# A change to a kernel

A Trainium2 kernel in Tile. Each change is traced through the code before it is run; then its result is given, and at the end why.

## The inputs

From the reference program:

~~~python
D_MODEL = 1024
BATCH = 1
SEQ = 512
DEPTH = 2
LRU_WIDTH = D_MODEL
LRU_BLOCKS = 16
LRU_BLOCK = LRU_WIDTH // LRU_BLOCKS
LRU_C = 8.0
CONV_WIDTH = 4
RET_HEADS = 4
RET_QK_DIM = D_MODEL // RET_HEADS
RET_V_DIM = D_MODEL // RET_HEADS
RET_CHUNK = 128
ROPE_BASE = 10000.0
EVEN_IN = 2 * LRU_WIDTH + RET_HEADS * (2 * RET_QK_DIM + 2 * RET_V_DIM)
EVEN_MIX = LRU_WIDTH + RET_HEADS * RET_V_DIM
SSM_INNER = 2 * D_MODEL
SSM_HEAD_DIM = 64
SSM_HEADS = SSM_INNER // SSM_HEAD_DIM
SSM_GROUPS = 4
SSM_STATE = 128
SSM_CHUNK = 128
SSM_CONV_DIM = SSM_INNER + 2 * SSM_GROUPS * SSM_STATE
SSM_IN = SSM_INNER + SSM_CONV_DIM + SSM_HEADS
PEER_HEADS = 8
PEER_KEYS = 128
PEER_EXPERTS = PEER_KEYS * PEER_KEYS
PEER_TOPK = 16
PEER_KEY_DIM = 128
PEER_TOKEN_BLOCK = 128
EPS = 1e-6
N_EVEN = (DEPTH + 1) // 2
N_ODD = DEPTH // 2
kernel_name = 'hybrid_lru_retention_ssd_peer'
~~~

The reference program's inputs, by name, type and shape:

~~~text
x: float32 [1, 512, 1024]
mix_norm: float32 [2, 1024]
ffn_norm: float32 [2, 1024]
final_norm: float32 [1024]
even_w_in: float32 [1, 1024, 6144]
lru_conv_w: float32 [1, 4, 1024]
lru_conv_b: float32 [1, 1024]
lru_w_a: float32 [1, 16, 64, 64]
lru_b_a: float32 [1, 1024]
lru_w_i: float32 [1, 16, 64, 64]
lru_b_i: float32 [1, 1024]
lru_lambda: float32 [1, 1024]
even_w_out: float32 [1, 2048, 1024]
ssm_w_in: float32 [1, 1024, 5152]
ssm_conv_w: float32 [1, 4, 3072]
ssm_conv_b: float32 [1, 3072]
ssm_dt_bias: float32 [1, 32]
ssm_a_log: float32 [1, 32]
ssm_d: float32 [1, 32]
ssm_norm: float32 [1, 2048]
ssm_w_out: float32 [1, 2048, 1024]
peer_w_q: float32 [2, 1024, 1024]
peer_sub_keys: float32 [2, 8, 2, 128, 64]
peer_u: float32 [2, 16384, 1024]
peer_v: float32 [2, 16384, 1024]
~~~

## The kernel

This version passes the check below. Parts that the changes do not touch are left out, as marked.

~~~python
# ... lines 1 to 3 stand in the diff
import concourse.bacc as bacc
import concourse.bass as bass
import concourse.tile as tile
from concourse import mybir
from concourse.bass_utils import run_bass_kernel_spmd
from concourse.masks import make_identity
F32 = mybir.dt.float32
BF = mybir.dt.bfloat16
I32 = mybir.dt.int32
U32 = mybir.dt.uint32
AF = mybir.ActivationFunctionType
OP = mybir.AluOpType
AX = mybir.AxisListType
PSUM = bass.MemoryType.PSUM
T = 512
NT = 4
D = 1024
KD = 8
EPS = 1e-6
HEADS = 8
TOPK = 16
NS = HEADS * TOPK
CAND = [16, 8, 5, 4, 3, 2, 2, 2, 1, 1, 1, 1, 1, 1, 1, 1]
NCAND = sum(CAND)
CAND8 = [8, 4, 2, 2, 1, 1, 1, 1]
NC8 = sum(CAND8)
NG = 1
# ... lines 31 to 39 stand in the diff
    nc.scalar.activation(hi, src, AF.Copy)
    return (lo_eng or nc.vector).tensor_tensor(lo, src, hi, op=OP.subtract)
def mm3(nc, out, pairs, start=True, stop=True):
    n = len(pairs)
    for i, ((ah, al), (bh, bl)) in enumerate(pairs):
        nc.tensor.matmul(out, ah, bh, start=start and i == 0, stop=False)
        nc.tensor.matmul(out, ah, bl, start=False, stop=False)
        nc.tensor.matmul(out, al, bh, start=False, stop=stop and i == n - 1)
# ... lines 48 to 54 stand in the diff
        nc = self.nc
        w = self.pool.tile([128, 1024], F32, tag="w32", name="w32", bufs=3)
        nc.sync.dma_start(w, self.drams.pop(0))
        hi = self.pool.tile([128, 1024], BF, tag="whi", name="whi", bufs=4)
# ... lines 59 to 65 stand in the diff
            self.emit()
        return tuple(p.rearrange("p (a b) -> p a b", a=a) for p in self.ready.pop(0))
def proj_t(nc, k, hT):
    w = k.W.next(KD)
    p = k.psum.tile([128, 512], F32, tag="mm", name="mm", bufs=3)
    mm3(nc, p, [((w[0][:, q], w[1][:, q]), (hT[0][:, q, :], hT[1][:, q, :])) for q in range(KD)])
    return p
def proj_rows(nc, k, hT):
    ps = [k.psum.tile([128, 512], F32, tag="acc", name="pr", bufs=4)[:, :256] for _ in range(NT)]
    for half in range(2):
        w = k.W.next(4)
        for i in range(NT):
            ts = slice(i * 128, (i + 1) * 128)
            mm3(nc, ps[i], [((hT[0][:, 4 * half + q, ts], hT[1][:, 4 * half + q, ts]), (w[0][:, q], w[1][:, q]))
                            for q in range(4)], start=half == 0, stop=half == 1)
    return ps
def norm_rows(nc, k, i, g, out):
    s = k.small.tile([128, 3], F32, tag="ss", name="ss", bufs=4)
    nc.scalar.activation(k.junk, k.x[i], AF.Square, accum_out=s[:, 0:1])
    nc.scalar.activation(s[:, 1:2], s[:, 0:1], AF.Sqrt, scale=1.0 / D, bias=k.eps)
    nc.vector.reciprocal(s[:, 2:3], s[:, 1:2])
    nc.vector.scalar_tensor_tensor(out, k.x[i], s[:, 2:3], g, op0=OP.mult, op1=OP.mult)
def norm_tile(nc, k, pool, i, g, hi, lo, keep=None, where=dict(tag="hrow", bufs=2)):
    h = keep
    if h is None:
        h = pool.tile([128, D], F32, name="hrow", **where)
    norm_rows(nc, k, i, g, h)
    for c in range(0, KD, 4):
        p = k.psum.tile([128, 4, 128], F32, tag="mm", name="tp", bufs=3)
        for q in range(4):
            nc.tensor.transpose(p[:, q, :], h[:, (c + q) * 128:(c + q + 1) * 128], k.ident)
        split(nc, p, hi[:, c:c + 4], lo[:, c:c + 4])
def gain(nc, pool, g_dram, where=dict(tag="gain", bufs=1)):
    g = pool.tile([128, D], F32, name="gain", **where)
    nc.sync.dma_start(g, g_dram.to_broadcast([128, D]))
    return g
def norm_all(nc, k, pool, one, g_dram):
    hi = one.tile([128, KD, T], BF, name="hhi")
    lo = one.tile([128, KD, T], BF, name="hlo")
    g = gain(nc, pool, g_dram)
    for i in range(NT):
        ts = slice(i * 128, (i + 1) * 128)
        norm_tile(nc, k, pool, i, g, hi[:, :, ts], lo[:, :, ts])
    return hi, lo
def softplus(nc, pool, x, n):
    def t(s):
        return pool.tile([128, n], F32, tag="sp" + s, name="sp" + s, bufs=1)
    e, s, s2, acc = t("e"), t("s"), t("s2"), pool.tile([128, n], F32, tag="spa", name="spa", bufs=2)
    nc.scalar.activation(e, x, AF.Abs)
    nc.scalar.activation(e, e, AF.Exp, scale=-1.0)
    nc.vector.tensor_scalar(s, e, 2.0, None, op0=OP.add)
    nc.vector.reciprocal(s, s)
    nc.vector.tensor_mul(s, s, e)
    nc.vector.tensor_mul(s2, s, s)
    nc.vector.tensor_scalar(acc, s2, 2.0 / 15, 2.0 / 13, op0=OP.mult, op1=OP.add)
    for c in (11, 9, 7, 5, 3, 1):
        nc.vector.tensor_mul(acc, acc, s2)
        nc.vector.tensor_scalar(acc, acc, 2.0 / c, None, op0=OP.add)
    nc.vector.tensor_mul(acc, acc, s)
    nc.vector.scalar_tensor_tensor(acc, x, 0.0, acc, op0=OP.max, op1=OP.add)
    return acc
def conv(nc, p, cols, out):
    nc.scalar.activation(out, p, AF.Identity, scale=cols[:, 3:4], bias=cols[:, 4:5])
    for s in (1, 2, 3):
        nc.vector.scalar_tensor_tensor(out[:, s:], p[:, :T - s], cols[:, 3 - s:4 - s], out[:, s:],
                                       op0=OP.mult, op1=OP.add)
def out_psum(k):
    return [[k.psum.tile([128, 512], F32, tag="acc", name="po", bufs=4) for _ in range(2)] for _ in range(2)]
def out_proj(nc, k, y, p, tiles, qs):
    for q in qs:
        w = k.W.next(2)
        for n, i in enumerate(tiles):
            ts = slice(i * 128, (i + 1) * 128)
            for c in range(2):
                mm3(nc, p[n][c], [((y[0][:, q, ts], y[1][:, q, ts]), (w[0][:, c], w[1][:, c]))],
                    start=q == 0, stop=q == 15)
def out_add(nc, k, p, tiles, scale=None):
    for n, i in enumerate(tiles):
        for c in range(2):
            xs = k.x[i][:, c * 512:(c + 1) * 512]
            if scale is None:
                nc.vector.tensor_add(xs, xs, p[n][c])
            else:
                nc.vector.scalar_tensor_tensor(xs, p[n][c], scale[i], xs, op0=OP.mult, op1=OP.add)
def layer0(tc, nc, k, A, mhi, mlo):
    with ExitStack() as es:
        work = es.enter_context(tc.tile_pool(name="work0", bufs=2, reuse_waits="tile"))
        one = es.enter_context(tc.tile_pool(name="one0", bufs=1, reuse_waits="tile"))
        cs = one.tile([128, 2, T], F32, name="cs")
        nc.sync.dma_start(cs, A["rope"])
        cols = one.tile([128, 8, 8], F32, name="cols")
        nc.sync.dma_start(cols, A["lru_cols"])
# ... lines 158 to 160 left out
        nc.vector.tensor_scalar(nl, cols[:, :, 7], -1.0, None, op0=OP.mult)
        sp = softplus(nc, one, nl, 8)
        sp2 = one.tile([128, 8], F32, name="sp2")
        nc.vector.tensor_scalar(sp2, sp, 2.0, None, op0=OP.mult)
        sp4 = one.tile([128, 8], F32, name="sp4")
        nc.vector.tensor_scalar(sp4, sp, -4.0, None, op0=OP.mult)
        hb = one.tile([128, 8, 2], F32, name="hb")
        nc.vector.tensor_scalar(hb, cols[:, :, 5:7], 0.5, None, op0=OP.mult)
        def tl(s, b=2):
            return work.tile([128, T], F32, tag=s, name=s, bufs=b)
        def lru(c, ga, xa):
            g = tl("g")
            g2 = tl("g2")
            nc.scalar.activation(g, ga, AF.Copy)
            nc.scalar.activation(g2, ga, AF.Square)
            nc.vector.scalar_tensor_tensor(g2, g2, 1.0 / 0.044715, g, op0=OP.add, op1=OP.mult)
            nc.scalar.activation(g2, g2, AF.Tanh, scale=0.044715 * math.sqrt(2 / math.pi))
            nc.vector.scalar_tensor_tensor(g, g2, 1.0, g, op0=OP.add, op1=OP.mult)
# ... lines 179 to 181 left out
            nc.sync.dma_start(gw, A["lru_gates"][c])
            pr = k.psum.tile([128, T], F32, tag="mm", name="mm", bufs=3)
            nc.tensor.matmul(pr, gw[:, 0, :], xc, start=True, stop=True)
            pi = k.psum.tile([128, T], F32, tag="mm", name="mm", bufs=3)
            nc.tensor.matmul(pi, gw[:, 1, :], xc, start=True, stop=True)
            tr, ti, th, ae = tl("tr", 1), tl("ti", 1), tl("th", 1), tl("ae", 1)
            nc.scalar.activation(tr, pr, AF.Tanh, scale=0.5, bias=hb[:, c, 0:1])
            nc.scalar.activation(ti, pi, AF.Tanh, scale=0.5, bias=hb[:, c, 1:2])
            nc.scalar.activation(th, tr, AF.Tanh, scale=sp2[:, c:c + 1], bias=sp2[:, c:c + 1])
            nc.scalar.activation(ae, tr, AF.Exp, scale=sp4[:, c:c + 1], bias=sp4[:, c:c + 1])
            nc.vector.scalar_tensor_tensor(xc, ti, 1.0, xc, op0=OP.add, op1=OP.mult)
            nc.vector.scalar_tensor_tensor(tr, ae, 1.0, th, op0=OP.add, op1=OP.mult)
# ... lines 194 to 212 left out
        def ret(h):
# ... lines 214 to 224 left out
                p = k.psum.tile([128, 512], F32, tag="mm", name="pS", bufs=3)[:, :n]
# ... lines 226 to 235 left out
                p = k.psum.tile([128, T], F32, tag="acc", name="py", bufs=4)
# ... lines 237 to 243 left out
            pm = k.psum.tile([128, T], F32, tag="mm", name="pm", bufs=3)
# ... lines 245 to 249 left out
            for e in range(2):
                pg = proj_t(nc, k, hT)
# ... lines 252 to 266 left out
def layer1(tc, nc, k, A, yhi, ylo):
    with ExitStack() as es:
        work = es.enter_context(tc.tile_pool(name="work1", bufs=2, reuse_waits="tile"))
        one = es.enter_context(tc.tile_pool(name="one1", bufs=1, reuse_waits="tile"))
# ... lines 271 to 291 left out
        def steps():
            s = Ctx()
            dx = one.tile([128, NT, 32], F32, name="dx")
            for i in range(NT):
                p = k.psum.tile([128, 512], F32, tag="mm", name="pd", bufs=3)[:, :32]
                ts = slice(i * 128, (i + 1) * 128)
# ... lines 298 to 303 left out
            pa = k.psum.tile([128, 512], F32, tag="mm", name="pa", bufs=3)[:, :NT * 32]
# ... lines 305 to 311 left out
        def core(g):
            xT = work.tile([128, 6, T], F32, tag="xT", name="xT", bufs=2)
            for c in range(6):
# ... lines 315 to 320 left out
                nc.vector.scalar_tensor_tensor(xT[:, c], t, 1.0, cv, op0=OP.add, op1=OP.mult)
            bch = work.tile([128, 2, T], BF, tag="bch", name="bch")
            bcl = work.tile([128, 2, T], BF, tag="bcl", name="bcl")
            split(nc, xT[:, 4:6], bch, bcl)
            sz = work.tile([128, NT, 512], F32, tag="sz", name="sz", bufs=2)
            for j in range(2):
                for i, p in enumerate(proj_rows(nc, k, hT)):
                    z = sz[:, i, j * 256:(j + 1) * 256]
                    nc.scalar.activation(z, p, AF.Tanh, scale=0.5)
                    nc.vector.scalar_tensor_tensor(z, z, 1.0, p, op0=OP.add, op1=OP.mult)
            for i in range(NT):
                chunk(g, i, xT, bch, bcl, sz)
        def chunk(g, i, xT, bch, bcl, sz):
            ts = slice(i * 128, (i + 1) * 128)
            hs = slice(g * 8, (g + 1) * 8)
            px = k.psum.tile([128, 4, 128], F32, tag="acc", name="px", bufs=4)
            for c in range(4):
                nc.tensor.transpose(px[:, c], xT[:, c, ts], k.ident)
            x = work.tile([128, 8, 64], F32, tag="xrow", name="xrow")
            nc.scalar.activation(x.rearrange("p a b -> p (a b)"), px.rearrange("p a b -> p (a b)"), AF.Copy)
            xd = work.tile([128, 8, 64], F32, tag="xd", name="xd", bufs=1)
            nc.vector.tensor_mul(xd, x, S.dt[:, i, hs, None].to_broadcast([128, 8, 64]))
            xh = work.tile([128, 8, 64], BF, tag="xh", name="xh")
            xl = work.tile([128, 8, 64], BF, tag="xl", name="xl")
            split(nc, xd, xh, xl)
            pc = k.psum.tile([128, 512], F32, tag="acc", name="pc", bufs=4)[:, :128]
            mm3(nc, pc, [((bch[:, 0, ts], bcl[:, 0, ts]), (bch[:, 1, ts], bcl[:, 1, ts]))])
            cb = work.tile([128, 128], F32, tag="cb", name="cb")
            nc.scalar.activation(cb, pc, AF.Copy)
            last = work.tile([128, 8], F32, tag="last", name="last")
            M = []
            for q in range(2):
                pq = k.psum.tile([128, 4, 128], F32, tag="mm", name="pq", bufs=3)
                nc.tensor.matmul(pq.rearrange("p a b -> p (a b)"), identb,
                                 far[:, None, :].to_broadcast([128, 4, 128]), start=True, stop=False)
                for j in range(4):
                    hh = g * 8 + q * 4 + j
                    nc.tensor.matmul(pq[:, j], S.a[:, i, hh:hh + 1].to_broadcast([128, 128]), tri,
                                     start=False, stop=j == 3)
                m = work.tile([128, 4, 128], F32, tag="m32", name="m32", bufs=1)
                for j in range(4):
                    hh = g * 8 + q * 4 + j
                    nc.scalar.activation(m[:, j], pq[:, j], AF.Exp, bias=S.na[:, i, hh:hh + 1])
                nc.vector.tensor_copy(last[:, q * 4:q * 4 + 4], pq[:, :, 127])
                nc.vector.tensor_mul(m, m, cb[:, None, :].to_broadcast([128, 4, 128]))
                mh = work.tile([128, 4, 128], BF, tag="mh", name="mh", bufs=3)
                ml = work.tile([128, 4, 128], BF, tag="ml", name="ml", bufs=3)
                split(nc, m, mh, ml)
                M.append((mh, ml))
            py = k.psum.tile([128, 8, 64], F32, tag="acc", name="py", bufs=4)
            for h in range(8):
                mh, ml = M[h // 4]
                mm3(nc, py[:, h], [((mh[:, h % 4], ml[:, h % 4]), (xh[:, h], xl[:, h]))])
            y = work.tile([128, 8, 64], F32, tag="y", name="y", bufs=1)
            nc.gpsimd.tensor_tensor(y, x, hp[:, 2, hs, None].to_broadcast([128, 8, 64]), op=OP.mult)
            nc.vector.tensor_add(y, y, py)
            if i:
                ph = work.tile([128, 8, 64], BF, tag="ph", name="ph", bufs=2)
                pl = work.tile([128, 8, 64], BF, tag="pl", name="pl", bufs=2)
                split(nc, prev[g], ph, pl)
                po = k.psum.tile([128, 8, 64], F32, tag="acc", name="po", bufs=4)
                mm3(nc, po.rearrange("p a b -> p (a b)"),
                    [((bch[:, 1, ts], bcl[:, 1, ts]),
                      (ph.rearrange("p a b -> p (a b)"), pl.rearrange("p a b -> p (a b)")))])
                yo = work.tile([128, 8, 64], F32, tag="xe", name="yo", bufs=2)
                nc.vector.tensor_mul(yo, po, S.ea[:, i, hs, None].to_broadcast([128, 8, 64]))
                nc.gpsimd.tensor_tensor(y, y, yo, op=OP.add)
            if i < NT - 1:
                pb = k.psum.tile([128, 512], F32, tag="acc", name="pb", bufs=4)[:, :128]
                nc.tensor.transpose(pb, xT[:, 4, ts], k.ident)
                bh = work.tile([128, 128], BF, tag="bh", name="bh")
                bl = work.tile([128, 128], BF, tag="bl", name="bl")
                split(nc, pb, bh, bl)
                ds = work.tile([128, 2, 8], F32, tag="ds", name="ds")
                nc.vector.tensor_add(ds[:, 0], last, S.na[:, i, hs])
                nc.scalar.activation(ds[:, 0], ds[:, 0], AF.Exp)
                xe = work.tile([128, 8, 64], F32, tag="xe", name="xe", bufs=2)
                nc.vector.tensor_mul(xe, xd, ds[:, 0, :, None].to_broadcast([128, 8, 64]))
                eh = work.tile([128, 8, 64], BF, tag="ph", name="eh", bufs=2)
                el = work.tile([128, 8, 64], BF, tag="pl", name="el", bufs=2)
                split(nc, xe, eh, el)
                pS = k.psum.tile([128, 8, 64], F32, tag="acc", name="pS", bufs=4)
                mm3(nc, pS.rearrange("p a b -> p (a b)"),
                    [((bh, bl), (eh.rearrange("p a b -> p (a b)"), el.rearrange("p a b -> p (a b)")))])
                if g not in prev:
                    st = prev[g] = work.tile([128, 8, 64], F32, tag="st", name="st")
                    nc.scalar.activation(st, pS, AF.Copy)
                else:
                    st = prev[g]
                    nc.scalar.activation(ds[:, 1], last, AF.Exp)
                    nc.vector.tensor_mul(st, st, ds[:, 1, :, None].to_broadcast([128, 8, 64]))
                    nc.vector.tensor_add(st, st, pS)
            yf = y.rearrange("p a b -> p (a b)")
            nc.vector.scalar_tensor_tensor(yf, yf, 0.5, sz[:, i], op0=OP.mult, op1=OP.mult)
            nc.scalar.activation(k.junk[:, :512], yf, AF.Square, accum_out=S.ss[:, i, g:g + 1])
            pt = k.psum.tile([128, 4, 128], F32, tag="acc", name="pt", bufs=4)
            for c in range(4):
                nc.tensor.transpose(pt[:, c], yf[:, c * 128:(c + 1) * 128], k.ident)
            for c in range(4):
                ch = 4 * g + c
                hi, lo = yhi[:, ch, ts], ylo[:, ch, ts]
                nc.scalar.activation(hi, pt[:, c], AF.Copy, scale=gn[:, ch:ch + 1])
                nc.vector.scalar_tensor_tensor(lo, pt[:, c], gn[:, ch:ch + 1], hi, op0=OP.mult, op1=OP.subtract)
        hT = norm_all(nc, k, work, one, A["mix_norm"][1:2])
        S = steps()
        for g in range(4):
            core(g)
        sc = []
        for i in range(NT):
            s = k.small.tile([128, 3], F32, tag="sst", name="sst", bufs=4)
            nc.vector.reduce_sum(s[:, 0:1], S.ss[:, i, :], axis=AX.X)
            nc.scalar.activation(s[:, 1:2], s[:, 0:1], AF.Sqrt, scale=1.0 / 2048, bias=k.eps)
            nc.vector.reciprocal(s[:, 2:3], s[:, 1:2])
            sc.append(s[:, 2:3])
    return sc
def layer(tc, nc, k, A, l):
    ut, vt = A["u"][l], A["v"][l]
    with ExitStack() as es:
        left = ExitStack()
        pr = es.enter_context(tc.tile_pool(name=f"ps_r{l}", bufs=1, space=PSUM, reuse_waits="tile"))
        k.psum = left.enter_context(tc.tile_pool(name=f"ps_m{l}", bufs=4, space=PSUM, reuse_waits="tile"))
        mix = left.enter_context(tc.tile_pool(name=f"mix{l}", bufs=1, reuse_waits="tile"))
        mhi = mix.tile([128, 16, T], BF, name="mhi")
        mlo = mix.tile([128, 16, T], BF, name="mlo")
        k.W.add([A["w0"][b] for b in range(48)] if l == 0 else [A["w1"][b] for b in range(40)])
        wo = [A[f"wo{l}"][b] for b in range(16)]
        k.W.share = 2
# ... lines 448 to 468 stand in the diff
        def dst(i):
            if i < ND:
                ts = slice(i * 128, (i + 1) * 128)
                HT[i] = hhi[:, :, ts], hlo[:, :, ts]
            else:
# ... lines 474 to 499 stand in the diff
            out_add(nc, k, p, (0, 1), scale)
# ... lines 501 to 542 stand in the diff
            o = 0
            for a in list(range(8)) + [8]:
                if a < 8:
                    n = CAND[a]
                    s1, s2 = top[:, :, 0, a:a + 1].to_broadcast([128, HEADS, n]), top[:, :, 1, :n]
                    i1, i2 = tf[:, :, 0, a:a + 1].to_broadcast([128, HEADS, n]), tf[:, :, 1, :n]
                else:
                    n = 8
                    s1, s2 = top[:, :, 0, 8:16], top[:, :, 1, 0:1].to_broadcast([128, HEADS, n])
                    i1, i2 = tf[:, :, 0, 8:16], tf[:, :, 1, 0:1].to_broadcast([128, HEADS, n])
# ... lines 553 to 567 stand in the diff
                if a < 4:
                    i1, i2 = tf[:, :, 0, a:a + 1].to_broadcast([128, HEADS, n]), tf[:, :, 1, :n]
                else:
# ... lines 571 to 593 stand in the diff
            eff = ef.rearrange("p h t -> p (h t)")
            gtf = gt.rearrange("p h t -> p (h t)")
            if i >= ND:
                idx[i] = one.tile([128, NS], I32, name=f"ix{i}")
                nc.vector.tensor_copy(idx[i], eff)
# ... lines 599 to 609 stand in the diff
            nc.tensor.transpose(pt[:, 0], e2[:, 1], k.ident)
            nc.tensor.transpose(pt[:, 1], e2[:, 0], k.ident)
# ... lines 612 to 725 stand in the diff
    with ExitStack() as es:
        const = es.enter_context(tc.tile_pool(name="const", bufs=1, reuse_waits="tile"))
        k.small = es.enter_context(tc.tile_pool(name="small", bufs=2, reuse_waits="tile"))
        k.W = Stream(nc, es.enter_context(tc.tile_pool(name="wst", bufs=1, reuse_waits="tile")))
        k.ident = const.tile([128, 128], F32, name="ident")
        make_identity(nc, k.ident)
        k.eps = const.tile([128, 1], F32, name="eps")
        nc.vector.memset(k.eps, EPS)
        k.junk = const.tile([128, D], BF, name="junk")
        k.x = []
        for i in range(NT):
            x = const.tile([128, D], F32, name=f"x{i}")
            nc.sync.dma_start(x, A["x"][i * 128:(i + 1) * 128, :])
            k.x.append(x)
        for l in range(2):
            layer(tc, nc, k, A, l)
        last = es.enter_context(tc.tile_pool(name="last", bufs=2, reuse_waits="tile"))
        g = last.tile([128, D], F32, tag="gain", name="gain", bufs=1)
        nc.sync.dma_start(g, A["final_norm"].to_broadcast([128, D]))
        for i in range(NT):
            h = last.tile([128, D], F32, tag="hrow", name="hrow", bufs=4)
            norm_rows(nc, k, i, g, h)
            nc.sync.dma_start(out[i * 128:(i + 1) * 128, :], h)
def cblocks(w):
    n = w.shape[1] // 128
    return w.reshape(KD, 128, n, 128).transpose(2, 1, 0, 3).reshape(n, 128, 1024)
def rblocks(w):
    k4, n = w.shape[0] // 512, w.shape[1] // 256
    return w.reshape(k4, 4, 128, n, 256).transpose(3, 0, 2, 1, 4).reshape(n * k4, 128, 1024)
def percol(a):
    return a.reshape(-1, 128).T
def arrays(i):
    i = {n: np.asarray(a) for n, a in i.items()}
# ... lines 759 to 765 left out
    wq, wk, wg = cblocks(w[:, 2048:3072]), cblocks(w[:, 3072:4096]), cblocks(w[:, 5120:])
    wv = rblocks(w[:, 4096:5120])
    order = []
    for g in range(4):
        s = slice(2 * g, 2 * g + 2)
        order += [np.stack([wx[s], wa[s]], axis=1).reshape(4, 128, 1024), wq[s], wk[s], wv[s], wg[s]]
# ... lines 772 to 776 left out
    for s, n in enumerate(("lru_w_a", "lru_w_i")):
# ... lines 778 to 784 left out
    for g in range(4):
        s, c = slice(g * 512, (g + 1) * 512), slice(g * 128, (g + 1) * 128)
        order += [cblocks(wx[:, s]), cblocks(wb[:, c]), cblocks(wc[:, c]), rblocks(wz[:, s])]
    d["w1"] = np.concatenate(order)
    d["w_dt"] = wdt.reshape(KD, 128, 32).transpose(1, 0, 2)
# ... lines 790 to 796 left out
    d["wq"] = np.stack([cblocks(i["peer_w_q"][l]) for l in range(2)])
    keys = np.zeros((2, 128, HEADS, 256), f)
# ... lines 799 to 801 left out
    for l in range(2):
        d[f"u{l}"], d[f"v{l}"] = i["peer_u"][l], i["peer_v"][l]
        d[f"ut{l}"] = i["peer_u"][l].reshape(KEYS, 128, KD, 128).transpose(0, 3, 2, 1).reshape(KEYS, 128, 1024)
# ... lines 805 to 814 left out
    d["cpos"] = np.concatenate([np.arange(NCAND)] + [starts[a] + np.arange(n) for a, n in enumerate(CAND8)]
                               ).astype(f).reshape(1, NCAND + NC8)
    d["iota"] = np.arange(128, dtype=f).reshape(1, 128)
    return {n: np.ascontiguousarray(a) for n, a in d.items()}
def kernel(**inputs):
    d = arrays(inputs)
    nc = bacc.Bacc("TRN2", target_bir_lowering=False, num_devices=1)
    A = {n: nc.dram_tensor(n + "_in", a.shape, mybir.dt.from_np(a.dtype), kind="ExternalInput").ap()
         for n, a in d.items()}
    for n in ("u", "v", "ut"):
        A[n] = [A[n + "0"], A[n + "1"]]
    out = nc.dram_tensor("out", (T, D), F32, kind="ExternalOutput").ap()
    with tile.TileContext(nc) as tc:
        program(tc, A, out)
    r = run_bass_kernel_spmd(nc, [{n + "_in": a for n, a in d.items()}], core_ids=[0])
    return r.results[0]["out"].reshape(1, T, D)
~~~

## The check

Each version is built for the chip and then run in the instruction-level simulator with its race detector on. The run must end, and the outputs must be finite and agree with the reference within bounds. A version can fail by a data race, a semaphore race, a deadlock, NaN or inf, wrong values, a read of memory that it has not written, or a refusal by the build. The simulator fills memory that was never written with NaN and refuses most reads of bytes that still belong to an earlier tile. Tile gives a tile its slot at its first write; tiles of one tag take their slots in the order in which the code first writes them, while other ready work may be reordered; a deadlock over slots is found when the kernel is built. The race detector takes semaphore waits and drains, with what follows from them, as order. Queue order serves between TensorE's matmuls and transposes, except in the row-tile case below; on another engine it does not order a compute instruction's write after an earlier compute instruction's read, whatever the distance. It also counts as data races, when nothing orders them, two engines on one PSUM bank and 32-partition quadrant, reads included; two matmuls from different row tiles of one tiling mode into one bank and quadrant; and two Pool instructions in which different Q7 cores both read or both write the same 16 partitions, the cores being counted from each operand's start partition. A wait on an engine's compute instruction covers its earlier compute instructions. Most reads of SBUF or PSUM bytes last written under another tensor's name are refused, padding included.

## Change 1, to the kernel above

~~~diff
--- before.py
+++ after.py
@@ -1,3 +1,4 @@
+import itertools
 import math
 from contextlib import ExitStack
 import numpy as np
@@ -31,9 +32,30 @@
 ND = NT - NG
 TD = ND * 128
 KEYS = 128
-PHASES = [22, 22, 21, 21, 21, 21]
+PHASES = [18, 22, 22, 22, 22, 22]
 MB = max(PHASES)
 GB = 16
+AHEAD = 12
+EARLY = 8
+LEAD = 6
+PACE = 1
+LATE = 8
+OUT1 = 6
+HEADS1 = 6
+UP1 = 4
+START = PHASES[0] - 1
+SPARE = MB - PHASES[0]
+FIRST = EARLY + AHEAD + SPARE
+def place(j):
+    if j < EARLY:
+        return 0
+    return 2 if EARLY + AHEAD <= j < FIRST else 1
+RUN = [0, FIRST]
+for b in range(1, KEYS):
+    kept = sum(place(j) == 1 for j in range(b, RUN[-1]))
+    RUN.append(min(KEYS, RUN[-1] + max(AHEAD + 1 - kept, 0)))
+assert RUN[-1] == KEYS and all(RUN[b + 1] > b for b in range(KEYS))
+SLACK = 10
 class Ctx:
     pass
 def split(nc, src, hi, lo, lo_eng=None):
@@ -48,7 +70,7 @@
 class Stream:
     def __init__(self, nc, pool, ahead=3):
         self.nc, self.pool, self.drams, self.ready, self.ahead = nc, pool, [], [], ahead
-        self.share, self.count = 0, 0
+        self.share, self.count, self.splits = 0, 0, []
     def add(self, drams):
         self.drams += drams
     def emit(self):
@@ -59,7 +81,7 @@
         lo = self.pool.tile([128, 1024], BF, tag="wlo", name="wlo", bufs=4)
         self.count += 1
         eng = nc.vector if self.share and self.count % self.share == 0 else nc.gpsimd
-        self.last = split(nc, w, hi, lo, eng)
+        self.splits.append(split(nc, w, hi, lo, eng))
         self.ready.append((hi, lo))
     def next(self, a):
         while len(self.ready) < self.ahead and self.drams:
@@ -448,21 +470,22 @@
         scale = (layer0, layer1)[l](tc, nc, k, A, mhi, mlo)
         k.lay = lay = es.enter_context(tc.tile_pool(name=f"lay{l}", bufs=2, side="right", reuse_waits="tile"))
         one = es.enter_context(tc.tile_pool(name=f"one_p{l}", bufs=1, side="right", reuse_waits="tile"))
+        late = ExitStack()
+        rt = late.enter_context(tc.tile_pool(name=f"rt{l}", bufs=2, side="right", reuse_waits="tile"))
         wq = [A["wq"][l, b] for b in range(8)]
-        k.W.add(wo + wo[:6] + wq + wo[6:] + wq)
+        k.W.add(wo + wo[:OUT1] + wq[:HEADS1] + wo[OUT1:] + wq[HEADS1:] + wq)
         hhi = one.tile([128, KD, TD], BF, name="hh")
         hlo = one.tile([128, KD, TD], BF, name="hl")
         hn = {}
         for i in range(ND, NT):
             hn[i] = one.tile([128, D], F32, name=f"hn{i}")
-        cpos = one.tile([128, NCAND + NC8, 8], BF, name="cpos")
-        cio = lay.tile([128, NCAND + NC8], F32, tag="cio", name="cio", bufs=1)
+        cpos = rt.tile([128, NCAND + NC8, 8], BF, tag="cpos", name="cpos", bufs=1)
+        cio = rt.tile([128, NCAND + NC8], F32, tag="cio", name="cio", bufs=1)
         nc.sync.dma_start(cio, A["cpos"].to_broadcast([128, NCAND + NC8]))
         nc.vector.tensor_copy(cpos, cio[:, :, None].to_broadcast([128, NCAND + NC8, 8]))
         i1T = one.tile([128, TD], BF, name="i1T")
         i2T = one.tile([128, TD], BF, name="i2T")
-        gh = one.tile([128, TD], BF, name="gh")
-        gl = one.tile([128, TD], BF, name="gl")
+        ghl = one.tile([128, 2, TD], BF, name="ghl")
         idx, gates = {}, {}
         SC = {}
         HT = {}
@@ -474,26 +497,24 @@
                 hx = lay.tile([128, 2, KD, 128], BF, tag="g", name="hx", bufs=7)
                 HT[i] = hx[:, 0], hx[:, 1]
             return HT[i]
+        def query(tiles, heads, pool, tag, bufs):
+            for i in tiles:
+                if i not in SC:
+                    SC[i] = lay.tile([128, HEADS, 128], F32, tag="g", name="qT", bufs=7)
+            hi, lo = HT[tiles[0]]
+            if len(tiles) > 1:
+                ts = slice(tiles[0] * 128, tiles[-1] * 128 + 128)
+                hi, lo = hhi[:, :, ts], hlo[:, :, ts]
+            for h in heads:
+                w = k.W.next(KD)
+                p = pool.tile([128, 512], F32, tag=tag, name="pq", bufs=bufs)
+                mm3(nc, p[:, :len(tiles) * 128], [((w[0][:, q], w[1][:, q]), (hi[:, q], lo[:, q])) for q in range(KD)])
+                for n, i in enumerate(tiles):
+                    nc.scalar.activation(SC[i][:, h], p[:, n * 128:(n + 1) * 128], AF.Copy)
         def tail():
             g = gain(nc, scratch, A["ffn_norm"][l:l + 1])
             def norm_ffn(i):
                 norm_tile(nc, k, scratch, i, g, *dst(i), hn.get(i))
-            def query(tiles):
-                for i in tiles:
-                    SC[i] = lay.tile([128, HEADS, 128], F32, tag="g", name="qT", bufs=7)
-                for h in range(HEADS):
-                    w = k.W.next(KD)
-                    p = k.psum.tile([128, 512], F32, tag="mm", name="pq", bufs=3)
-                    if tiles[-1] < ND:
-                        ts = slice(tiles[0] * 128, tiles[-1] * 128 + 128)
-                        mm3(nc, p[:, :len(tiles) * 128],
-                            [((w[0][:, q], w[1][:, q]), (hhi[:, q, ts], hlo[:, q, ts])) for q in range(KD)])
-                    for n, i in enumerate(tiles):
-                        hi, lo = HT[i]
-                        o = p[:, n * 128:(n + 1) * 128]
-                        if tiles[-1] >= ND:
-                            mm3(nc, o, [((w[0][:, q], w[1][:, q]), (hi[:, q], lo[:, q])) for q in range(KD)])
-                        nc.scalar.activation(SC[i][:, h], o, AF.Copy)
             y = (mhi, mlo)
             p = out_psum(k)
             out_proj(nc, k, y, p, (0, 1), range(16))
@@ -501,42 +522,53 @@
             norm_ffn(0)
             norm_ffn(1)
             p = out_psum(k)
-            out_proj(nc, k, y, p, (2, 3), range(6))
-            query([0, 1])
-            route(0)
-            route(1)
-            out_proj(nc, k, y, p, (2, 3), range(6, 16))
+            out_proj(nc, k, y, p, (2, 3), range(OUT1))
+            query([0, 1], range(HEADS1), k.psum, "mm", 3)
+            steps = [routing(0), routing(1)]
+            for st in steps:
+                for _ in itertools.islice(st, 2 * HEADS1):
+                    pass
+            out_proj(nc, k, y, p, (2, 3), range(OUT1, 16))
+            query([0, 1], range(HEADS1, HEADS), k.psum, "mm", 3)
             with tc.high_priority(offset=3000):
-                out_add(nc, k, p, (2, 3), scale)
+                out_add(nc, k, p[:1], (2,), scale)
                 norm_ffn(2)
-                norm_ffn(3)
-            query([2, 3])
+                out_add(nc, k, p[1:], (3,), scale)
+            query([2], range(HEADS), k.psum, "mm", 3)
+            for st in steps:
+                for _ in st:
+                    pass
+            norm_ffn(3)
         def route(i):
+            for _ in routing(i):
+                pass
+        def routing(i):
             wk = lay.tile([128, 1024], F32, tag="g", name="wk", bufs=7)
             top = wk[:, 0:256].rearrange("p (h q t) -> p h q t", h=HEADS, q=2)
             tf = wk[:, 256:512].rearrange("p (h q t) -> p h q t", h=HEADS, q=2)
             best = wk[:, 512:640].rearrange("p (h t) -> p h t", h=HEADS)
             ef = wk[:, 768:896].rearrange("p (h t) -> p h t", h=HEADS)
             gt = wk[:, 896:1024].rearrange("p (h t) -> p h t", h=HEADS)
-            pf = lay.tile([128, HEADS, TOPK], BF, tag="pf", name="pf")
-            ui = lay.tile([128, 384], U32, tag="ui", name="ui", bufs=1)
+            pf = rt.tile([128, HEADS, TOPK], BF, tag="pf", name="pf")
+            ui = rt.tile([128, 384], U32, tag="ui", name="ui", bufs=1)
             ti = ui[:, 0:256].rearrange("p (h q t) -> p h q t", h=HEADS, q=2)
             pos = ui[:, 256:384].rearrange("p (h t) -> p h t", h=HEADS)
             for h in range(HEADS):
-                key = lay.tile([128, 256], F32, tag="key", name="key")
+                key = rt.tile([128, 256], F32, tag="key", name="key")
                 nc.scalar.dma_start(key, A["keys"][l, h])
                 ps = pr.tile([128, 512], F32, tag="r", name="ps")[:, :256]
                 nc.tensor.matmul(ps, SC[i][:, h], key, start=True, stop=True)
-                sc = lay.tile([128, 2, 128], F32, tag="sc", name="sc", bufs=2)
+                sc = rt.tile([128, 2, 128], F32, tag="sc", name="sc", bufs=2)
                 nc.scalar.activation(sc.rearrange("p a b -> p (a b)"), ps, AF.Copy)
                 for p in range(2):
-                    s2 = lay.tile([128, 128], F32, tag="sc2", name="sc2")
+                    s2 = rt.tile([128, 128], F32, tag="sc2", name="sc2")
                     s = sc[:, p]
                     nc.vector.max(top[:, h, p, 0:8], s)
                     nc.vector.max_index(ti[:, h, p, 0:8], top[:, h, p, 0:8], s)
                     nc.vector.match_replace(s2, top[:, h, p, 0:8], s, -3.0e38)
                     nc.vector.max(top[:, h, p, 8:16], s2)
                     nc.vector.max_index(ti[:, h, p, 8:16], top[:, h, p, 8:16], s2)
+                    yield
             nc.vector.tensor_copy(tf, ti)
             cc = lay.tile([128, 2, HEADS, NCAND], F32, tag="g", name="cc", bufs=7)
             cand, ce = cc[:, 0], cc[:, 1]
@@ -553,15 +585,17 @@
                 nc.vector.tensor_tensor(cand[:, :, o:o + n], s1, s2, op=OP.add)
                 nc.vector.scalar_tensor_tensor(ce[:, :, o:o + n], i1, 128.0, i2, op0=OP.mult, op1=OP.add)
                 o += n
+            yield
             for h in range(HEADS):
-                c2 = lay.tile([128, NCAND], F32, tag="c2", name="c2")
+                c2 = rt.tile([128, NCAND], F32, tag="c2", name="c2")
                 nc.vector.max(best[:, h, 0:8], cand[:, h])
                 nc.vector.max_index(pos[:, h, 0:8], best[:, h, 0:8], cand[:, h])
                 nc.vector.match_replace(c2, best[:, h, 0:8], cand[:, h], -3.0e38)
                 nc.vector.max(best[:, h, 8:16], c2)
                 nc.vector.max_index(pos[:, h, 8:16], best[:, h, 8:16], c2)
+                yield
             nc.vector.tensor_copy(pf, pos)
-            c8 = lay.tile([128, HEADS, NC8], F32, tag="c8", name="c8", bufs=1)
+            c8 = rt.tile([128, HEADS, NC8], F32, tag="c8", name="c8", bufs=1)
             o = 0
             for a in range(5):
                 n = CAND8[a] if a < 4 else 4
@@ -571,23 +605,26 @@
                     i1, i2 = tf[:, :, 0, 4:8], tf[:, :, 1, 0:1].to_broadcast([128, HEADS, n])
                 nc.vector.scalar_tensor_tensor(c8[:, :, o:o + n], i1, 128.0, i2, op0=OP.mult, op1=OP.add)
                 o += n
+            yield
             for j0, h0, nh in ((0, 0, 8), (8, 0, 4), (8, 4, 4)):
                 n = NCAND if j0 else NC8
                 src = (ce if j0 else c8)[:, h0:h0 + nh, :, None].to_broadcast([128, nh, n, 8])
                 at = cpos[:, None, :n] if j0 else cpos[:, None, NCAND:]
-                eq = lay.tile([128, 4 * NCAND * 8], BF, tag="eq", name="eq", bufs=1)[:, :nh * n * 8]
+                eq = rt.tile([128, 4 * NCAND * 8], BF, tag="eq", name="eq", bufs=1)[:, :nh * n * 8]
                 eq = eq.rearrange("p (h c j) -> p h c j", h=nh, c=n)
                 nc.vector.tensor_tensor(eq, at.to_broadcast([128, nh, n, 8]),
                                         pf[:, h0:h0 + nh, None, j0:j0 + 8].to_broadcast([128, nh, n, 8]),
                                         op=OP.is_equal)
-                em = lay.tile([128, 4 * NCAND * 8], F32, tag="em", name="em", bufs=1)[:, :nh * n * 8]
+                yield
+                em = rt.tile([128, 4 * NCAND * 8], F32, tag="em", name="em", bufs=1)[:, :nh * n * 8]
                 em = em.rearrange("p (h c j) -> p h c j", h=nh, c=n)
                 nc.vector.tensor_tensor(em, eq, src, op=OP.mult)
                 nc.vector.tensor_reduce(ef[:, h0:h0 + nh, j0:j0 + 8], em.rearrange("p h c j -> p h j c"),
                                         op=OP.add, axis=AX.X)
+                yield
             nc.vector.tensor_tensor(gt, best, best[:, :, 0:1].to_broadcast([128, HEADS, TOPK]), op=OP.subtract)
             nc.scalar.activation(gt, gt, AF.Exp)
-            s = lay.tile([128, HEADS], F32, tag="es", name="es")
+            s = rt.tile([128, HEADS], F32, tag="es", name="es")
             nc.vector.tensor_reduce(s, gt, op=OP.add, axis=AX.X)
             nc.vector.reciprocal(s, s)
             nc.vector.tensor_mul(gt, gt, s[:, :, None].to_broadcast([128, HEADS, TOPK]))
@@ -599,11 +636,11 @@
                 gates[i] = one.tile([128, NS], F32, name=f"gt{i}")
                 nc.vector.tensor_copy(gates[i], gtf)
                 return
-            ei = lay.tile([128, 2, NS], I32, tag="ei", name="ei", bufs=1)
+            ei = rt.tile([128, 2, NS], I32, tag="ei", name="ei", bufs=1)
             nc.vector.tensor_copy(ei[:, 0], eff)
             nc.vector.tensor_scalar(ei[:, 1], ei[:, 0], 7, None, op0=OP.logical_shift_right)
             nc.vector.tensor_scalar(ei[:, 0], ei[:, 0], 127, None, op0=OP.bitwise_and)
-            e2 = lay.tile([128, 2, NS], F32, tag="e2", name="e2", bufs=1)
+            e2 = rt.tile([128, 2, NS], F32, tag="e2", name="e2", bufs=1)
             nc.vector.tensor_copy(e2, ei)
             ts = slice(i * 128, (i + 1) * 128)
             pt = pr.tile([128, 4, 128], F32, tag="r", name="pt")
@@ -612,114 +649,163 @@
             nc.tensor.transpose(pt[:, 2], gtf, k.ident)
             nc.scalar.activation(i1T[:, ts], pt[:, 0], AF.Copy)
             nc.scalar.activation(i2T[:, ts], pt[:, 1], AF.Copy)
-            split(nc, pt[:, 2], gh[:, ts], gl[:, ts])
-        b = 0
-        for n in PHASES:
-            k.W.add([A["ut"][l][j] for j in range(b, b + n)] + [A["v"][l][j * 128:(j + 1) * 128] for j in range(b, b + n)])
-            b += n
+            split(nc, pt[:, 2], ghl[:, 0, ts], ghl[:, 1, ts])
+        uw = [A["ut"][l][j] for j in range(KEYS)]
+        vw = [A["v"][l][j * 128:(j + 1) * 128] for j in range(KEYS)]
+        k.W.add(uw[:UP1] + wq)
+        for b in range(KEYS):
+            k.W.add(uw[max(UP1, RUN[b]):RUN[b + 1]] + [vw[b]])
         scratch = left.enter_context(tc.tile_pool(name=f"scr{l}", bufs=1, reuse_waits="tile"))
         tail()
         left.close()
         k.W.share = 0
         with ExitStack() as e2:
             work = e2.enter_context(tc.tile_pool(name=f"work_p{l}", bufs=2, reuse_waits="tile"))
-            psum = k.psum = e2.enter_context(tc.tile_pool(name=f"ps_p{l}", bufs=2, space=PSUM, reuse_waits="tile"))
+            psum = k.psum = e2.enter_context(tc.tile_pool(name=f"ps_p{l}", bufs=1, space=PSUM, reuse_waits="tile"))
             iot = work.tile([128, KEYS, GB], BF, name="iot", bufs=1)
-            io = lay.tile([128, 128], F32, tag="sc2", name="io")
+            io = work.tile([128, 128], F32, name="io", bufs=1)
             nc.sync.dma_start(io, A["iota"].to_broadcast([128, 128]))
             nc.vector.tensor_copy(iot, io[:, :, None].to_broadcast([128, KEYS, GB]))
             def gather(tab, i, s):
                 g = lay.tile([128, D], F32, tag="g", name="g", bufs=7)
-                with tc.issue_after(k.W.last.ins):
+                with tc.issue_after(k.W.splits[-PACE].ins):
                     nc.gpsimd.indirect_dma_start(out=g, out_offset=None, in_=tab,
                                                  in_offset=bass.IndirectOffsetOnAxis(ap=idx[i][:, s:s + 1], axis=0))
                 return g
             def gathered():
-                for i in range(ND, NT):
-                    h = one.tile([128, NS], F32, name=f"hk{i}")
-                    for s in range(NS):
-                        g = gather(ut, i, s)
-                        nc.vector.tensor_tensor_reduce(k.junk, g, hn[i], op0=OP.mult, op1=OP.add, scale=1.0, scalar=0.0,
-                                                       accum_out=h[:, s:s + 1])
-                        yield
-                    nc.scalar.activation(h, h, AF.Gelu_apprx_tanh)
-                    nc.vector.tensor_mul(h, h, gates[i])
-                    for s in range(NS):
-                        g = gather(vt, i, s)
-                        nc.vector.scalar_tensor_tensor(k.x[i], g, h[:, s:s + 1], k.x[i], op0=OP.mult, op1=OP.add)
-                        yield
+                todo = [(tab, i, s) for i in range(ND, NT) for tab in (0, 1) for s in range(NS)]
+                rows = []
+                h = {i: one.tile([128, NS], F32, name=f"hk{i}") for i in range(ND, NT)}
+                for n in range(len(todo) + LEAD):
+                    if n < len(todo):
+                        tab, i, s = todo[n]
+                        rows.append(gather((ut, vt)[tab], i, s))
+                    if n >= LEAD:
+                        tab, i, s = todo[n - LEAD]
+                        g = rows.pop(0)
+                        if tab == 0:
+                            with tc.issue_after(mark[0]):
+                                nc.vector.tensor_tensor_reduce(k.junk, g, hn[i], op0=OP.mult, op1=OP.add, scale=1.0,
+                                                               scalar=0.0, accum_out=h[i][:, s:s + 1])
+                            if s == NS - 1:
+                                nc.scalar.activation(h[i], h[i], AF.Gelu_apprx_tanh)
+                                nc.vector.tensor_mul(h[i], h[i], gates[i])
+                        else:
+                            with tc.issue_after(mark[0]):
+                                nc.vector.scalar_tensor_tensor(k.x[i], g, h[i][:, s:s + 1], k.x[i], op0=OP.mult,
+                                                               op1=OP.add)
+                    yield
+            mark = [None]
             steps = gathered()
-            left = [2 * KEYS - PHASES[0], NG * 2 * NS]
+            ticks = KEYS - START + KEYS - RUN[START + 1] - SLACK
+            pace = [0, 0]
             def tick():
-                n = -(-left[1] // max(left[0], 1))
-                for _ in range(n):
-                    next(steps, None)
-                left[0] -= 1
-                left[1] -= n
+                pace[0] += 1
+                want = -(-pace[0] * (NG * 2 * NS + LEAD) // ticks)
+                for _ in itertools.islice(steps, want - pace[1]):
+                    pass
+                pace[1] = want
             H = {}
             def up(b):
                 w = k.W.next(KD)
-                p = psum.tile([128, 512], F32, tag="u", name="pu", bufs=2)[:, :TD]
+                p = (psum if b >= FIRST or b % 3 == 0 else ahead).tile([128, 512], F32, tag="u", name="pu")[:, :TD]
                 mm3(nc, p, [((w[0][:, q], w[1][:, q]), (hhi[:, q], hlo[:, q])) for q in range(KD)])
-                H[b] = work.tile([128, TD], F32, tag="H", name="H", bufs=MB)
+                if place(b) == 0:
+                    H[b] = he.tile([128, TD], F32, name="He")
+                elif place(b) == 2:
+                    H[b] = G0[:, MB - FIRST + b]
+                else:
+                    H[b] = work.tile([128, TD], F32, tag="H", name="H", bufs=AHEAD + 1)
                 nc.scalar.activation(H[b], p, AF.Gelu_apprx_tanh)
             def gate_group(G, t0, b0, n):
                 ts = slice(t0, t0 + GB)
                 o2 = work.tile([128, KEYS, GB], BF, tag="o2", name="o2")
+                eng = nc.vector if b0 else nc.gpsimd
                 nc.vector.tensor_tensor(o2, iot, i2T[:, None, ts].to_broadcast([128, KEYS, GB]), op=OP.is_equal)
                 o1 = work.tile([128, 3, MB, GB], BF, tag="o1", name="o1")[:, :, :n]
                 nc.vector.tensor_tensor(o1[:, 0], iot[:, b0:b0 + n], i1T[:, None, ts].to_broadcast([128, n, GB]),
                                         op=OP.is_equal)
-                nc.vector.tensor_tensor(o1[:, 1], o1[:, 0], gh[:, None, ts].to_broadcast([128, n, GB]), op=OP.mult)
-                nc.vector.tensor_tensor(o1[:, 2], o1[:, 0], gl[:, None, ts].to_broadcast([128, n, GB]), op=OP.mult)
-                pv = [psum.tile([128, 512], F32, tag="v", name="pg", bufs=5)[:, :GB * MB]
-                      .rearrange("p (t s b) -> p t s b", t=GB // 2, s=2) for _ in range(2)]
-                for t in range(GB):
-                    nc.tensor.matmul(pv[t // 8][:, t % 8, :, :n], o2[:, :, t], o1[:, 1:3, :, t], start=True, stop=True)
-                gs = work.tile([128, MB, GB], F32, tag="gs", name="gs", bufs=1)
+                nc.vector.tensor_tensor(o1[:, 1:3], o1[:, 0:1].to_broadcast([128, 2, n, GB]),
+                                        ghl[:, :, None, ts].to_broadcast([128, 2, n, GB]), op=OP.mult)
                 for c in range(2):
-                    gv = gs[:, :n, c * 8:c * 8 + 8]
-                    nc.scalar.activation(gv, pv[c][:, :, 0, :n].rearrange("p t b -> p b t"), AF.Copy)
-                    nc.vector.tensor_add(G[:, :n, t0 + c * 8:t0 + c * 8 + 8], gv,
-                                         pv[c][:, :, 1, :n].rearrange("p t b -> p b t"))
-            b0 = 0
+                    if b0:
+                        pv = pr.tile([128, 512], F32, tag="r", name="pg")
+                    else:
+                        pv = ahead.tile([128, 512], F32, tag="g", name="pg", bufs=3)
+                    pv = pv[:, :GB * MB].rearrange("p (t s b) -> p t s b", t=GB // 2, s=2)
+                    for t in range(8):
+                        nc.tensor.matmul(pv[:, t, :, :n], o2[:, :, c * 8 + t], o1[:, 1:3, :, c * 8 + t], start=True, stop=True)
+                    gs = work.tile([128, 8, 2, MB], F32, tag="gs", name="gs")[:, :, :, :n]
+                    nc.scalar.activation(gs, pv[:, :, :, :n], AF.Copy)
+                    gv = gs.rearrange("p t s b -> p s b t")
+                    eng.tensor_tensor(G[:, :n, t0 + c * 8:t0 + c * 8 + 8], gv[:, 0], gv[:, 1], op=OP.add)
+            def gate_tile(q):
+                pool = gb if q % 2 else work
+                return pool.tile([128, MB, TD], F32, tag="G", name="G", bufs=1)
+            for i in range(2, ND):
+                route(i)
+            G = G0 = gate_tile(0)
+            pre = ExitStack()
+            ahead = pre.enter_context(tc.tile_pool(name=f"ps_a{l}", bufs=2, space=PSUM, reuse_waits="tile"))
+            he = late.enter_context(tc.tile_pool(name=f"early{l}", bufs=EARLY, side="right", reuse_waits="tile"))
+            groups = range(0, TD, GB)
+            for t0 in groups:
+                gate_group(G, t0, 0, PHASES[0])
+            for j in range(RUN[1]):
+                if j == UP1:
+                    query(range(ND, NT), range(HEADS), pr, "r", 1)
+                up(j)
+            pre.close()
+            ps_v = e2.enter_context(tc.tile_pool(name=f"ps_v{l}", bufs=1, space=PSUM, reuse_waits="tile"))
+            acc = [ps_v.tile([128, 512], F32, name=f"acc{j}") for j in range(2 * ND)]
+            def block(b, g):
+                if b:
+                    for j in range(RUN[b], RUN[b + 1]):
+                        up(j)
+                        if b > START:
+                            tick()
+                a = work.tile([128, TD], F32, tag="a32", name="a32")
+                nc.vector.tensor_mul(a, H[b], g)
+                ah = work.tile([128, TD], BF, tag="ah", name="ah")
+                al = work.tile([128, TD], BF, tag="al", name="al")
+                mark[0] = split(nc, a, ah, al).ins
+                w = k.W.next(2)
+                for i in range(ND):
+                    ts = slice(i * 128, (i + 1) * 128)
+                    for c in range(2):
+                        mm3(nc, acc[2 * i + c], [((ah[:, ts], al[:, ts]), (w[0][:, c], w[1][:, c]))],
+                            start=b == 0, stop=b == KEYS - 1)
+            others = itertools.chain(*(routing(i) for i in range(max(2, ND), NT)))
+            b, gb = 0, None
             for q, n in enumerate(PHASES):
-                G = work.tile([128, MB, TD], F32, tag="G", name="G", bufs=1)
-                groups = list(range(0, TD, GB))
-                if q == 0:
-                    for i in range(2, ND):
-                        route(i)
-                for t0 in groups:
-                    gate_group(G, t0, b0, n)
+                more, Gn, lag = iter(groups if q + 1 < len(PHASES) else ()), None, LATE if q == 0 else 0
+                done = 0
                 for j in range(n):
-                    up(b0 + j)
-                    if q > 0:
+                    if b < LATE:
+                        for _ in itertools.islice(others, 7):
+                            pass
+                    elif b == LATE:
+                        for _ in others:
+                            pass
+                        late.close()
+                        gb = e2.enter_context(tc.tile_pool(name=f"gate{l}", bufs=1, side="right", reuse_waits="tile"))
+                    if j == lag and q + 1 < len(PHASES):
+                        Gn = gate_tile(q + 1)
+                    want = min(len(groups), -(-(j + 1 - lag) * len(groups) // max(n - 2 - lag, 1)))
+                    for t0 in itertools.islice(more, max(want - done, 0)):
+                        gate_group(Gn, t0, b - j + n, PHASES[q + 1])
+                        done += 1
+                    block(b, G[:, j])
+                    if b >= START:
                         tick()
-                if q == 0:
-                    for i in range(max(2, ND), NT):
-                        route(i)
-                acc = [psum.tile([128, 512], F32, tag="v", name="acc", bufs=5) for _ in range(2 * ND - 1)]
-                acc.append(pr.tile([128, 512], F32, tag="r", name="acc"))
-                for j in range(n):
-                    a = work.tile([128, TD], F32, tag="a32", name="a32")
-                    nc.vector.tensor_mul(a, H[b0 + j], G[:, j])
-                    ah = work.tile([128, TD], BF, tag="ah", name="ah", bufs=3)
-                    al = work.tile([128, TD], BF, tag="al", name="al", bufs=3)
-                    split(nc, a, ah, al)
-                    w = k.W.next(2)
-                    for i in range(ND):
-                        ts = slice(i * 128, (i + 1) * 128)
-                        for c in range(2):
-                            mm3(nc, acc[2 * i + c], [((ah[:, ts], al[:, ts]), (w[0][:, c], w[1][:, c]))],
-                                start=j == 0, stop=j == n - 1)
-                    tick()
-                for i in range(ND):
-                    for c in range(2):
-                        xs = k.x[i][:, c * 512:(c + 1) * 512]
-                        nc.vector.tensor_add(xs, xs, acc[2 * i + c])
-                b0 += n
+                    b += 1
+                G = Gn
             for _ in steps:
                 pass
+            for i in range(ND):
+                for c in range(2):
+                    xs = k.x[i][:, c * 512:(c + 1) * 512]
+                    nc.vector.tensor_add(xs, xs, acc[2 * i + c])
 def program(tc, A, out):
     nc = tc.nc
     k = Ctx()
~~~

### Trace

1. The diff, hunk by hunk.
 - Head: `PHASES = [18, 22, ...]`, new constants, `place`, `RUN`.
 - `Stream`: `splits` list replaces `last`.
 - `layer`: pool `rt` (right side, on `late`) takes the routing tags `ui`, `key`, `sc`, `sc2`, `c2`, `eq`, `em` and others; `gh`/`gl` become `ghl`; the weight order changes.
 - `query` moves out and takes a head range and a PSUM pool; `tail` splits heads 6 + 2; `route` becomes the generator `routing`.
 - Weight list for up/down follows `RUN`; PSUM pools become `ps_p`, `ps_a`, `ps_v`.
 - `gathered` gets a lead of 6; `up` gets three homes for `H`; `gate_group` is pipelined; `block` accumulates over all 128 blocks in six `acc` banks; `gate` pool opens at `b == LATE`.

2. `RUN` by hand. FIRST = 8+12+4 = 24. b=1: `range(1, 24)` keeps 8..19, that is 12, so RUN[2] = 25. b=2..8: kept 13, RUN stays 25. b=9: 12, RUN[10] = 26. b=20: RUN[21] = 37. b=21..24 add nothing. b=25: 38, then RUN[b+1] = b+13 until 128. Both asserts hold. Live place-1 tiles reach 13, and `H` has `bufs=AHEAD + 1` = 13. Closed.

3. Does the weight stream match its consumers? Added: wo, wo[:6], wq[:6], wo[6:], wq[6:], wq, uw[:4], wq, then per block uw[max(4,RUN[b]):RUN[b+1]] and vw[b]. Consumed: `out_proj` 16, 6; `query` 6; `out_proj` 10; `query` 2; tile 2's 8 heads; `up(0..3)`; tile 3's 8 heads at `j == UP1`; up 4..23; vw[0]; then up 24, vw[1]. These agree.

4. PSUM banks. Tail: r 1, mm 3, acc 4 = 8. Preamble: r 1, u 1, ahead u 2, ahead g 3 = 7. After `pre.close()`: r 1, u 1, acc 6 = 8. `up` for b ≥ 24 uses `psum`, so `ahead` is not touched after its close. Each `acc` tile is one whole bank, started only at `b == 0`. Closed.

5. SBUF in bytes at the peak.
 - const about 18976, small 256, wst 28672: 47904.
 - work_p: iot 4096, io 512, H 19968, o2 8192, o1 4224, gs 2816, G 33792, a32 3072, ah 1536, al 1536 = 79744, running 127648.
 - lay 7×4096 = 28672, running 156320.
 - one: 12288 + 4096 + 1536 + 1536 + 1536 = 20992, running 177312.
 - Before LATE: rt about 21376 plus early 12288 = 33664. After: gate 33792, total 211104.
 The Trainium skill gives about 208 KiB = 212992 usable. It fits, by about 1,700 bytes.

6. New operands. `o1[:, 1:3]` has three free dims, the form `eq` already had. The Pool add in `gate_group` for `b0 == 0` reads `gs` and writes `G`, both SBUF, so the skill's ban on GpSimd in PSUM ("PSUM — Partial Sum Buffer") is kept. G0 rows 18..21 are written by `up(20..23)`, before blocks 20..23 read them.

7. G slot: `gate_tile(2)` shares `work`'s one G slot with G0. Its first write comes at b=18, while G0 rows 18..21 are read in blocks 20..23. Does that lock? The adds into Gn wait; they hold gs, o1, o2 and r. Blocks 18..23 need `H`, `G` from `gb`, a32, ah, al, weights, u and acc, none held by these adds. They may go ahead, after which G0 is released. No cycle.

8. Tag "g", 7 slots. SC0, SC1, wk0, wk1, SC2, cc0, cc1, then hx. hx needs SC0 or wk0 released, which routing(0) brings about if it can finish. Gathers: LEAD 6 plus one makes 7. That tag closes on condition that routing(0) finishes.

9. Can it? In `tail`: `steps = [routing(0), routing(1)]`, then `for st in steps: for _ in itertools.islice(st, 2 * HEADS1)`. There is one `yield` per (h, p), so routing(0) emits heads 0..5 and stops, then routing(1) emits heads 0..5, and only later `for _ in st` emits heads 6, 7 of routing(0). Both use `ui = rt.tile([128, 384], U32, tag="ui", name="ui", bufs=1)`. Routing(0) first writes ui at head 0 with `nc.vector.max_index(ti[:, h, p, 0:8], ...)`, and still writes `ti` at heads 6, 7, reads it in `tensor_copy(tf, ti)`, and uses `pos` until `tensor_copy(pf, pos)`.
 Routing(1)'s first `max_index` is the first write of the second ui tile, so it waits until the first is released, after `tensor_copy(pf, pos)` of routing(0).

10. Can reordering let routing(0) run ahead, as in step 7? Its heads 6, 7 need fresh `key`, `ps` (tag "r", one bank), `sc` (`bufs=2`) and `s2` (tag "sc2", two slots), which follow routing(1)'s heads 0..5 in first-write order.
 - Routing(1) head 0, p=0: `max`, `match_replace` into s2 slot A, second `max` all run; both `max_index` lines wait on ui. The last one reads s2, so slot A is held.
 - p=1: s2 slot B is held the same way; sc slot 1 is held by the `max_index(..., s)` readers.
 - Head 1: its sc takes the other slot; its s2 has no slot.
 - Head 2: its `ps` is filled, but `activation(sc..., ps, AF.Copy)` has no sc slot, so bank r stays held. Head 3's `ps` waits.
 - Routing(0) head 6 needs `ps`, sc and s2 after all of these. None comes.

11. The cycle: ui(1) waits for ui(0)'s release; that needs routing(0) heads 6, 7; those need sc2/sc/r slots behind routing(1)'s heads; those slots are held by `max_index` into ui(1). Could the old code show ui's single slot to be enough? It ran `route(0)` whole before `route(1)`, so ui(0) was finished first. No priority changes this: `high_priority` covers only `out_add` and `norm_ffn(2)`, and `pf`, with two slots, is not involved. The suspicion stands.

12. Remaining places. `tick`: 195 in the divisor against 111+94 = 205 calls, with the rest drained by `for _ in steps`. `mark[0]` is set by block 0 before the first tick at b=17. `late.close()` at b=8 follows He's last read at block 7 and the full drain of `others`, and `gate_tile(1)` comes after `gb` opens. These close.

13. Weighing: space and banks fit, the stream order agrees, and the G0 reuse can resolve by reordering. The single `ui` slot across two interleaved generators gives a slot cycle on every schedule, in layer 0's tail, before any value is produced. The forecast is a deadlock found by the build.

Verdict before the run: it deadlocks (chance of passing: 5 in 100).

### Result

The version deadlocked.

~~~text
DeadlockException: Deadlock detected!
Tile ui_3511 (needed by I-3520, InstMaxIndex from kernel.py::567) is waiting for a slot of tag 'ui' (without tag= or offset=, a tile's tag is its name) of pool 'rt0' (bufs=1); all of that tag's slots are held by ui_3400.
Tile sc2_3536 (needed by I-3539, InstMatchReplace from kernel.py::568) is waiting for a slot of tag 'sc2' (without tag= or offset=, a tile's tag is its name) of pool 'rt0' (bufs=2); all of that tag's slots are held by sc2_3518, sc2_3524.
Tile ps_3568 (needed by I-3569, InstMatmult from kernel.py::560) is waiting for a slot of tag 'r' of pool 'ps_r0' (bufs=1); all of that tag's slots are held by ps_3550.
Tile sc_3552 (needed by I-3553, InstActivation from kernel.py::562) is waiting for a slot of tag 'sc' (without tag= or offset=, a tile's tag is its name) of pool 'rt0' (bufs=2); all of that tag's slots are held by sc_3516, sc_3534.
Tile key_3602 (needed by I-3603, InstDMACopy from kernel.py::558) is waiting for a slot of tag 'key' (without tag= or offset=, a tile's tag is its name) of pool 'rt0' (bufs=2); all of that tag's slots are held by key_3566, key_3584.
Tile whi_5500 (needed by I-5502, InstActivation from kernel.py::62) is waiting for a slot of tag 'whi' (without tag= or offset=, a tile's tag is its name) of pool 'wst' (bufs=4); all of that tag's slots are held by whi_4085, whi_4117, whi_5434, whi_5467.
Tile w32_5597 (needed by I-5598, InstDMACopy from kernel.py::79) is waiting for a slot of tag 'w32' (without tag= or offset=, a tile's tag is its name) of pool 'wst' (bufs=3); all of that tag's slots are held by w32_5498, w32_5531, w32_5565.
If the tiles on a line above must be live at the same time, raise bufs= for their tag or give some of them another tag.
  line 913, in kernel: with tile.TileContext(nc) as tc:
~~~

## Trying a fix

Steps 9 to 11 found this fault. `ui_3511` is routing(1)'s tile, waiting for the only slot of tag 'ui', held by routing(0)'s `ui_3400`; `sc2_3536`, `ps_3568` and `sc_3552` are the queue of step 10. Both `ui` tiles must live together, so the tag needs two slots.

~~~diff
--- before.py
+++ after.py
@@ -551,5 +551,5 @@
             gt = wk[:, 896:1024].rearrange("p (h t) -> p h t", h=HEADS)
             pf = rt.tile([128, HEADS, TOPK], BF, tag="pf", name="pf")
-            ui = rt.tile([128, 384], U32, tag="ui", name="ui", bufs=1)
+            ui = rt.tile([128, 384], U32, tag="ui", name="ui", bufs=2)
             ti = ui[:, 0:256].rearrange("p (h q t) -> p h q t", h=HEADS, q=2)
             pos = ui[:, 256:384].rearrange("p (h t) -> p h t", h=HEADS)
~~~

With two slots, routing(1)'s `max_index` lines can run, so sc2, sc and r drain and routing(0) reaches heads 6 and 7. Tags c8, eq, em, ei and e2 are used only in the sequential part. The extra 1536 bytes raise the stage before LATE to 177312 + 22912 + 12288 = 212512, only about 300 below the usable space of about 212,800, while the later stage stays at 211104. That margin and a hidden fault in the G or gather pipeline are the main risks. Chance of passing: 77 in 100.

The patched version passed the check.

The pass confirms that a second `ui` slot lets the build order the interleaved routings, and that the run then ends with right values; the patched version was not run on a chip. The patch cures the fault. It adds no ordering and keeps the six-head interleaving, giving up only 1536 bytes per partition while `rt` is open. The other one-slot tags that `routing` takes from `rt` are first written after the interleaved part, so they need no mending.

## Why change 1 failed

The deciding rule: slots of a tag go out in the code's order of first writes, so `ui` of `routing(1)` must wait for the last use of `ui` of `routing(0)`, while heads 6 and 7 of `routing(0)` queue behind heads 0 to 5 of `routing(1)`. The passing kernel also had `bufs=1`, but ran `route(0)` whole before `route(1)`, which protected these lines.

On a chip. The build stops while the instructions are being ordered, so no program exists and nothing reaches a chip.

The trace in hindsight. The forecast was right. Steps 9 to 11 decided it: step 9 found the single `ui` slot under two interleaved generators, and step 10 predicted the held slots of `sc2`, `r` and `sc`. The recounts agree: `RUN[10]` = 26, 13 live `H` tiles, 211104 bytes after `gate`, 205 tick calls against 195. Step 12 is wrong that `for _ in steps` drains a rest: `want` reaches 262, the number of yields in `gathered`, at the 195th tick, so the last ten ticks and that loop find nothing left. This has no part in the failure. The pass of the patched version settles for the check the doubts of steps 5, 7 and 8: space, the reuse of G0's slot and the 7 slots of "g". With the patch the peak moves to the stage before `late.close()`: 210976 + 1536 = 212512 bytes, under the usable space of about 212,800 by about 300.

To carry over. When a routine that ran to its end is made a generator and two instances are interleaved, check every tile that lives across a yield at which the other instance is advanced. Where the later instance first writes its tile of that tag before the earlier one's last use in the code, the tag needs a slot for each, unless the earlier one can finish with the slots that the waiting later one leaves free. Otherwise the later instance can fill the short-lived tags that the earlier one still needs. A tag such as `eq`, used only after the interleaved part, can keep one slot.
